# A change to a kernel

A Trainium2 kernel in Tile. Each change is traced through the code before it is run; then its result is given, and at the end why.

## The inputs

From the reference program:

~~~python
D_MODEL = 1024
BATCH = 1
SEQ = 256
DEPTH = 1
MEM_LEN = 256
D_MIX = D_MODEL
DSA_HEADS = 8
DSA_HEAD_DIM = 64
IDX_HEADS = 8
IDX_DIM = 32
TOPK_MAX = 256
Q_BLOCK = 128
GLA_HEADS = 4
GLA_DK = 64
GLA_DV = 128
GLA_GATE_RANK = 16
GLA_GATE_TEMP = 16.0
GLA_CHUNK = 64
ROPE_THETA = 500000.0
ROPE_FRACTION = 4
XATTN_HEADS = 4
XATTN_HEAD_DIM = D_MODEL // XATTN_HEADS
PEER_N_KEYS = 128
PEER_N_EXPERTS = PEER_N_KEYS * PEER_N_KEYS
PEER_HEADS = 8
PEER_D_KEY = 256
PEER_TOPK = 16
PEER_BLOCK = 128
LN_EPS = 1e-5
RMS_EPS = 1e-6
DEEPNORM_ALPHA = (2.0 * DEPTH) ** 0.25
DEEPNORM_BETA = (8.0 * DEPTH) ** -0.25
IN_SPLITS = (
    DSA_HEADS * DSA_HEAD_DIM,
    DSA_HEADS * DSA_HEAD_DIM,
    DSA_HEADS * DSA_HEAD_DIM,
    IDX_HEADS * IDX_DIM,
    IDX_DIM,
    IDX_HEADS,
    GLA_HEADS * GLA_DK,
    GLA_HEADS * GLA_DK,
    GLA_HEADS * GLA_DV,
    GLA_GATE_RANK,
    GLA_HEADS * GLA_DV,
)
IN_WIDTH = sum(IN_SPLITS)
kernel_name = "hybrid_dsa_gla_peer_deepnorm"
~~~

## The kernel

This version passes the check below. Parts that the changes do not touch are left out, as marked.

~~~python
import itertools
import math
from contextlib import ExitStack
import numpy as np
import concourse.bacc as _bacc
import concourse.bass as bass
import concourse.tile as _tile
from concourse import mybir
from concourse._compat import with_exitstack
from concourse.bass_utils import run_bass_kernel_spmd
FT = mybir.dt.float32
FR = mybir.dt.float32r
BF = mybir.dt.bfloat16
I32 = mybir.dt.int32
U32 = mybir.dt.uint32
AF = mybir.ActivationFunctionType
OP = mybir.AluOpType
AX = mybir.AxisListType
PSUM = bass.MemoryType.PSUM
S, DM = 256, 1024
CD = 640
CH, CG = CD // 2, DM - CD
NEG = -1.0e30
GONE = -3.0e38
QP = 0
ND = 18
UGB = 4
KV = (3, 5, 7, 8, 9)
KL = 1
UM = (3, 2, 4)
ALPHA = 2.0 ** 0.25
MAGIC = 12582912.0
TWO_PI_1 = 6.28125
# ... lines 34 to 36 left out
PI_LIM = 3.1415925
@with_exitstack
def kernel_body(ctx: ExitStack, tc, I, out):
    nc = tc.nc
    vec, act, pe, gp = nc.vector, nc.scalar, nc.tensor, nc.gpsimd
    ctxA, ctxB, ctxP, ctxH = [ExitStack() for _ in range(4)]
    consts = ctx.enter_context(tc.tile_pool(name="consts", bufs=1))
    keep = ctx.enter_context(tc.tile_pool(name="keep", bufs=2))
    gath = ctx.enter_context(tc.tile_pool(name="gath", bufs=5))
    ugat = ctx.enter_context(tc.tile_pool(name="ugat", bufs=3))
    wpool = ctxA.enter_context(tc.tile_pool(name="wpool", bufs=3))
    pers = ctxA.enter_context(tc.tile_pool(name="pers", bufs=1))
    work = ctxA.enter_context(tc.tile_pool(name="work", bufs=1))
    small = ctxA.enter_context(tc.tile_pool(name="small", bufs=2))
    pmm = ctxP.enter_context(tc.tile_pool(name="pmm", bufs=4, space=PSUM))
    psm = ctxP.enter_context(tc.tile_pool(name="psm", bufs=4, space=PSUM))
    def mmt(name="mm"):
        return pmm.tile([128, 512], FT, tag="mm", name=name)
    def smt(name="sm"):
        return psm.tile([128, 512], FT, tag="sm", name=name)
    def load(pool, name, shape, dt=FT, src=None, tag=None, eng=None):
        t = pool.tile(shape, dt, name=name, tag=tag or name)
        (eng or nc.sync).dma_start(out=t, in_=I[name] if src is None else src)
        return t
    def bcast_row(ap, n):
        return bass.AP(tensor=ap.tensor, offset=ap.offset, ap=[[0, 128], [1, n]])
    def wget(nm):
        if nm in first:
            return first.pop(nm)
        src = I[nm]
        t = wpool.tile([128, 8, 256], FT, tag="w", name="w")
        nc.sync.dma_start(out=t[:, :, :src.shape[2]], in_=src)
        return t
    xT = wpool.tile([128, 8, S], FT, tag="w", name="xT")
    w0 = wpool.tile([128, 8, 256], FT, tag="w", name="w0")
    for k in range(2):
        nc.sync.dma_start(out=xT[:, 4 * k:4 * k + 4], in_=I["xT"][:, 4 * k:4 * k + 4])
        nc.sync.dma_start(out=w0[:, 4 * k:4 * k + 4], in_=I["w0a"][:, 4 * k:4 * k + 4])
    first = {}
    first.update(w0a=w0, w0b=wget("w0b"))
    freq = load(pers, "freq", [128, 12])
    ident = load(consts, "ident", [128, 128])
    causn = load(pers, "causn", [128, 128])
    gup = load(pers, "gup", [16, 256])
    gbias = load(pers, "gbias", [128, 2])
    rst = load(pers, "rst", [128, 256])
    gmask = load(pers, "gmask", [128, 128], I32)
    ng = load(pers, "ng", [128, 128], src=bcast_row(I["ng"], 128))
    iot = load(consts, "iot", [128, 128])
    keysT = load(pers, "keysT", [128, 2, 128])
    kiT = pers.tile([128, S], FT, name="kiT")
    kT = pers.tile([128, 4, S], FT, name="kT")
    vD = pers.tile([128, 2, 512], FT, name="vD")
    xkT = pers.tile([128, 8, 256], FT, name="xkT")
    xv = pers.tile([128, 2, DM], FT, name="xv")
    attnz = pers.tile([128, 4, 128], FT, name="attnz")
    gp.memset(attnz, 0.0)
    state = [pers.tile([128, 2, 128], FT, name="st%d" % i) for i in range(3)]
    def rsqrt(dst, src, eps, n, small):
        a = small.tile([128, n], FT, tag="rsa%d" % n, name="rsa")
        y = small.tile([128, n], FT, tag="rsy%d" % n, name="rsy")
        t = small.tile([128, n], FT, tag="rst%d" % n, name="rst_")
        vec.tensor_scalar(a, src, float(eps), None, op0=OP.add)
        yi, ai = y.bitcast(I32), a.bitcast(I32)
        vec.tensor_scalar(yi, ai, 1, None, op0=OP.arith_shift_right)
        vec.tensor_scalar(yi, yi, -1, 0x5F3759DF, op0=OP.mult, op1=OP.add)
        for it in range(3):
            if n == 1:
                vec.scalar_tensor_tensor(t, y, a, y, op0=OP.mult, op1=OP.mult)
            else:
                vec.tensor_mul(t, y, y)
                vec.tensor_mul(t, t, a)
            vec.tensor_scalar(t, t, -0.5, 1.5, op0=OP.mult, op1=OP.add)
            vec.tensor_mul(dst if it == 2 else y, y, t)
    def norm_rows(row):
        gb = wpool.tile([128, 2, DM], FT, tag="w", name="ln")
        for i in range(2):
            nc.sync.dma_start(out=gb[:, i], in_=bcast_row(I["lnr"][row + i:row + i + 1, :], DM))
        return gb[:, 0], gb[:, 1]
    def layer_norm(r, gb, dst, small):
        st = small.tile([128, 2, 6], FT, tag="bn", name="bn")
        for i in range(2):
            vec.bn_stats(out=st[:, i], in_=r[:, i * 512:(i + 1) * 512])
        mv = small.tile([128, 2], FT, tag="mv", name="mv")
        vec.bn_aggr(out=mv, in_=st)
        rs = small.tile([128, 1], FT, tag="rs", name="rs")
        rsqrt(rs, mv[:, 1:2], 1e-5, 1, small)
        for i in range(2):
            js = slice(i * 512, (i + 1) * 512)
            vec.scalar_tensor_tensor(r[:, js], r[:, js], mv[:, 0:1], gb[0][:, js], op0=OP.subtract, op1=OP.mult)
            vec.scalar_tensor_tensor(dst[:, js], r[:, js], rs, gb[1][:, js], op0=OP.mult, op1=OP.add)
    def rotary(x, half, cs, sn, n):
        x1, x2 = x[:, :, 0:half], x[:, :, half:2 * half]
        cb = cs[:, None, :].to_broadcast([128, n, half])
        sb = sn[:, None, :].to_broadcast([128, n, half])
        t = [work.tile([128, n, half], FT, tag="ro%d%d" % (half, i), name="ro") for i in range(4)]
        vec.tensor_mul(t[0], x1, cb)
        vec.tensor_mul(t[1], x2, sb)
        vec.tensor_mul(t[2], x2, cb)
        vec.tensor_mul(t[3], x1, sb)
        vec.tensor_sub(x1, t[0], t[1])
        vec.tensor_add(x2, t[2], t[3])
    def softmax_rows(ps, scale, nh, nk, bias, p, h0, step=1):
        pv = ps[:, :nh * nk].rearrange("p (h s) -> p h s", h=nh)
        mx = small.tile([128, nh], FT, tag="mx%d" % nh, name="mx")
        nm = small.tile([128, nh], FT, tag="nm%d" % nh, name="nm")
        sm = small.tile([128, nh], FT, tag="sm%d" % nh, name="sm")
        if bias is not None:
            lm = work.tile([128, nh, nk], FT, tag="lm", name="lm")
            vec.tensor_tensor(lm, pv, bias[:, None, :nk].to_broadcast([128, nh, nk]), op=OP.add)
        else:
            lm = pv
        vec.tensor_reduce(out=mx, in_=lm, axis=AX.X, op=OP.max)
        vec.tensor_scalar(nm, mx, -scale, None, op0=OP.mult)
        for h in range(nh):
            act.activation(p[:, h0 + h * step, :nk], lm[:, h, :], AF.Exp, scale=scale, bias=nm[:, h:h + 1],
                           accum_out=sm[:, h:h + 1])
        vec.reciprocal(sm, sm)
        for h in range(nh):
            vec.tensor_scalar(p[:, h0 + h * step, :nk], p[:, h0 + h * step, :nk], sm[:, h:h + 1], None, op0=OP.mult)
    def split(src, n):
        hi = gath.tile([128, 4, n], FR, tag="gd", name="whi")
        lo = gath.tile([128, 4, n], FR, tag="gd", name="wlo")
        act.activation(hi, src, AF.Copy)
        vec.tensor_sub(lo, src, hi.bitcast(FT))
        return hi, lo
    def pair(name):
        return [wpool.tile([128, 8, S], FR, tag="sp", name=name + h, bufs=4) for h in "hl"]
    def split_to(x, cs, ts, src):
        act.activation(x[0][:, cs, ts], src, AF.Copy)
        vec.tensor_sub(x[1][:, cs, ts], src, x[0][:, cs, ts].bitcast(FT))
    def parts(a, b):
        return ((a[0], b[0]), (a[0], b[1]), (a[1], b[0]))
    def proj(xP, nms, ps):
        o = 0
        for nm in nms:
            w = wget(nm)
            n = I[nm].shape[2]
            for k in range(2):
                wp = split(w[:, 4 * k:4 * k + 4, :n], n)
                for b in range(2):
                    for c in range(4):
                        for m, (l, r) in enumerate(parts(xP, wp)):
                            pe.matmul(ps[b][:, o:o + n], lhsT=l[:, 4 * k + c, b * 128:(b + 1) * 128], rhs=r[:, c, :],
                                      start=(k == 0 and c == 0 and m == 0), stop=(k == 1 and c == 3 and m == 2))
            o += n
    def projT(nm, xP, ps):
        w = wget(nm)
        for k in range(2):
            wp = split(w[:, 4 * k:4 * k + 4, :], 256)
            products_T(wp[0], wp[1], xP, ps, k)
    def products_T(hi, lo, xP, ps, k):
        for e in range(2):
            for c in range(4):
                for m, (l, r) in enumerate(parts((hi, lo), xP)):
                    pe.matmul(ps[e][:, 0:S], lhsT=l[:, c, e * 128:(e + 1) * 128], rhs=r[:, 4 * k + c, :],
                              start=(k == 0 and c == 0 and m == 0), stop=(k == 1 and c == 3 and m == 2))
    def transpose8(src, x, b):
        for g in range(2):
            p = smt("tp")
            for i in range(4):
                c = 4 * g + i
                pe.transpose(p[:, i * 128:(i + 1) * 128], src[:, c * 128:(c + 1) * 128], ident)
            split_to(x, slice(4 * g, 4 * g + 4), TS[b], p.rearrange("p (c t) -> p c t", c=4))
    TS = [slice(0, 128), slice(128, 256)]
    B2 = range(2)
    def rr(*gens):
        gens = list(gens)
        while gens:
            for g in list(gens):
                if next(g, "end") == "end":
                    gens.remove(g)
            yield
    def two(fn):
        return rr(fn(0), fn(1))
    H2, PK = {}, {}
    V = [dict(), dict()]
    def angles(b):
        pos = load(small, "positions", [128, 1], I32, src=I["positions"][TS[b], :])
        cs = work.tile([128, 12], FT, tag="cs", name="cs", bufs=2)
        sn = work.tile([128, 12], FT, tag="sn", name="sn", bufs=2)
        pf = small.tile([128, 1], FT, tag="pf", name="pf")
        an = small.tile([128, 12], FT, tag="an", name="an")
        kk = small.tile([128, 12], FT, tag="kk", name="kk")
        vec.tensor_copy(pf, pos)
        vec.tensor_scalar(an, freq, pf, None, op0=OP.mult)
        vec.tensor_scalar(kk, an, 1.0 / (2.0 * math.pi), MAGIC, op0=OP.mult, op1=OP.add)
        vec.tensor_scalar(kk, kk, MAGIC, None, op0=OP.subtract)
        for cc in (TWO_PI_1, TWO_PI_2, TWO_PI_3):
            vec.scalar_tensor_tensor(an, kk, -cc, an, op0=OP.mult, op1=OP.add)
        vec.tensor_scalar(an, an, PI_LIM, -PI_LIM, op0=OP.min, op1=OP.max)
        act.activation(sn, an, AF.Sin)
        vec.scalar_tensor_tensor(an, an, -1.0, an, op0=OP.mult, op1=OP.max)
        vec.tensor_scalar(an, an, -1.0, math.pi / 2, op0=OP.mult, op1=OP.add)
        act.activation(cs, an, AF.Sin)
        V[b]["cs"], V[b]["sn"] = cs, sn
    def proj_in(nms, name, shape, n, bufs=2):
        ps = [mmt() for _ in B2]
        proj(xP, nms, ps)
        for b in B2:
            t = V[b][name]
            act.activation(t, ps[b][:, :n] if len(t.shape) == 2 else
                           ps[b][:, :n].rearrange("p (h d) -> p h d", d=t.shape[2]), AF.Copy)
    def index_keys(b):
        qi, ts = V[b]["qi"], TS[b]
        rotary(qi[:, :288].rearrange("p (h d) -> p h d", d=32), 4, V[b]["cs"][:, 8:12], V[b]["sn"][:, 8:12], 9)
        k4 = work.tile([128, 4, 32], FT, tag="k4", name="k4")
        vec.tensor_copy(k4, qi[:, None, 256:288].to_broadcast([128, 4, 32]))
        pt = smt("tp")
# ... lines 246 to 249 left out
        qiT = V[b]["qiT"] = work.tile([128, 2, 128], FT, tag="qiT", name="qiT", bufs=2)
        vec.tensor_copy(qiT, pt[:, 0:256].rearrange("p (a t) -> p a t", a=2))
        vec.tensor_copy(kiT[:, ts], pt[:, 256:384])
        glr = V[b]["glr"] = small.tile([16, 128], FT, tag="glr", name="glr")
        vec.tensor_copy(glr, pt[:16, 384:512])
    def index_select(b):
        ts, nk = TS[b], 128 * (b + 1)
        qiT, qi = V[b]["qiT"], V[b]["qi"]
        wi = small.tile([128, 8], FT, tag="wi", name="wi")
        vec.tensor_scalar(wi, qi[:, 288:296], 8 ** -0.5, None, op0=OP.mult)
        sc = V[b]["sc"] = work.tile([128, 256], FT, tag="sc", name="sc", bufs=2)
        for g in range(4):
# ... lines 262 to 266 left out
            rl = work.tile([128, 2, 256], FT, tag="rl", name="rl", bufs=2)
# ... lines 268 to 278 left out
        m8 = small.tile([128, 8], FT, tag="m8", name="m8")
# ... lines 280 to 288 left out
    def sparse_attention(b):
# ... lines 290 to 292 left out
        qT = work.tile([128, 4, 128], FT, tag="qT", name="qT", bufs=2)
        for i, dst in ((0, qT), (1, kT[:, :, ts])):
# ... lines 295 to 300 left out
        for gg in range(2):
            pp = work.tile([128, 4, 256], FT, tag="pp", name="pp", bufs=3)
# ... lines 303 to 311 left out
            for g in range(2):
# ... lines 313 to 317 left out
                pT = work.tile([128, 2, 2, 128], FT, tag="pT", name="pT", bufs=2)
# ... lines 319 to 328 left out
    def linear_attention(b):
        ts = TS[b]
        glr, gqk, gr, gv = V[b]["glr"], gqkT[:, :, ts], V[b]["gr"], V[b]["gv"]
# ... lines 332 to 335 left out
        gl = [work.tile([128, 4, 256], FT, tag="pp", name="gl", bufs=3) for _ in range(2)]
# ... lines 337 to 342 left out
        act.activation(za, za, AF.Exp, scale=-1.0)
        act.activation(za, za, AF.Ln, bias=1.0)
        vec.scalar_tensor_tensor(z, z, 0.0, za, op0=OP.min, op1=OP.subtract)
        bc = col(2).rearrange("p (a b c) -> p a b c", a=2, b=2)
        vec.tensor_tensor_scan(col(2), rst, col(0), 0.0, op0=OP.mult, op1=OP.add)
        bl = small.tile([128, 2, 2], FT, tag="bl", name="bl")
        vec.tensor_scalar(bl, bc[:, :, :, 63], 1.0 / 16, None, op0=OP.mult)
        dec = small.tile([128, 2, 2], FT, tag="dec", name="dec")
        act.activation(dec, bl, AF.Exp)
        e1, e2, e3 = [col(k).rearrange("p (a b c) -> p a b c", a=2, b=2) for k in (3, 4, 5)]
        act.activation(e1, bc, AF.Exp, scale=1.0 / 16)
        act.activation(e2, bc, AF.Exp, scale=-1.0 / 16)
# ... lines 355 to 359 left out
        qd = work.tile([128, 2, 128], FT, tag="qd", name="qd", bufs=2)
# ... lines 361 to 376 left out
        ket = work.tile([128, 2, 128], FT, tag="ket", name="ket")
# ... lines 378 to 415 left out
        sq = work.tile([128, 4, 128], FT, tag="rl", name="sq", bufs=2)
        ms = small.tile([128, 4], FT, tag="ms", name="ms")
# ... lines 418 to 420 left out
        rt = small.tile([128, 4], FT, tag="rr", name="rr")
        rsqrt(rt, ms, 1e-6, 4, small)
        yield
        yg = work.tile([128, 512], FT, tag="lm", name="yg")
# ... lines 425 to 427 left out
        sg = work.tile([128, 512], FT, tag="rl", name="sg", bufs=2)
        act.activation(sg, gr, AF.Exp, scale=-1.0)
        vec.tensor_scalar(sg, sg, 1.0, None, op0=OP.add)
# ... lines 431 to 433 left out
        pt = smt("tp")
# ... lines 435 to 438 left out
    def memory_keys():
# ... lines 440 to 449 left out
        for i in range(4):
# ... lines 451 to 454 left out
            yield
    def residual(xP_, nm, src, dst):
        for i in range(2):
            ps = [mmt() for _ in B2]
            proj(xP_, ["%s%d" % (nm, 2 * i), "%s%d" % (nm, 2 * i + 1)], ps)
            cs = slice(i * 512, (i + 1) * 512)
            for b in B2:
                vec.scalar_tensor_tensor(dst[b][:, cs], src[b][:, cs], ALPHA, ps[b], op0=OP.mult, op1=OP.add)
    def memory_attention(b):
        ts = TS[b]
        px = [None, None]
        for i in range(2):
            px[i] = work.tile([128, 4, 256], FT, tag="pp", name="px", bufs=3)
# ... lines 468 to 480 left out
            pT = work.tile([128, 2, 2, 128], FT, tag="pT", name="pT", bufs=2)
# ... lines 482 to 492 left out
    def pick(b, h0, n):
        ei, gt, sel = PK[b]["ei"], PK[b]["gt"], PK[b]["sel"]
        hs = slice(h0 * 16, (h0 + n) * 16)
        v = small.tile([128, n, 2, 16], FT, tag="v16", name="v16")
        ix = small.tile([128, n, 2, 16], U32, tag="i16", name="i16")
        ixf = small.tile([128, n, 2, 16], BF, tag="i16f", name="i16f")
        rows = [(S12[b, h0 + i][:, e, :], v[:, i, e, :], ix[:, i, e, :]) for i in range(n) for e in range(2)]
        yield from best16(rows, 3)
        act.copy(ixf, ix)
        cd = work.tile([128, n, 16, 16], FT, tag="lm", name="cd", bufs=1)
        for i in range(n):
            vec.tensor_tensor(cd[:, i], v[:, i, 0, :, None].to_broadcast([128, 16, 16]),
                              v[:, i, 1, None, :].to_broadcast([128, 16, 16]), op=OP.add)
        yield
        tv = small.tile([128, n, 16], FT, tag="tv", name="tv")
        tp = small.tile([128, n, 16], U32, tag="tpi", name="tpi")
        yield from best16([(cd[:, i].rearrange("p a b -> p (a b)"), tv[:, i], tp[:, i]) for i in range(n)], 2)
        ab = small.tile([128, 2, n * 16], U32, tag="ab", name="ab")
        abf = small.tile([128, 2, n * 16], BF, tag="abf", name="abf")
        tpf = tp.rearrange("p n r -> p (n r)")
        vec.tensor_scalar(ab[:, 0, :], tpf, 4, None, op0=OP.logical_shift_right)
        vec.tensor_scalar(ab[:, 1, :], tpf, 15, None, op0=OP.bitwise_and)
        act.copy(abf, ab)
        ohs = [work.tile([128, n, 16, 16], BF, tag="rl", name="oh", bufs=2) for _ in range(2)]
        for e in range(2):
            vec.tensor_tensor(ohs[e].rearrange("p n r c -> p (n r) c"),
                              abf[:, e, :, None].to_broadcast([128, n * 16, 16]),
                              iob[:, None, :].to_broadcast([128, n * 16, 16]), op=OP.is_equal)
            yield
        for e in range(2):
            for i in range(n):
                vec.tensor_tensor(ohs[e][:, i], ohs[e][:, i], ixf[:, i, e, None, :].to_broadcast([128, 16, 16]),
                                  op=OP.mult)
            yield
        for e in range(2):
            vec.tensor_reduce(out=sel[:, e, hs], in_=ohs[e].rearrange("p n r c -> p (n r) c"), axis=AX.X, op=OP.add)
            yield
        vec.scalar_tensor_tensor(ei[:, hs], sel[:, 0, hs], 128.0, sel[:, 1, hs], op0=OP.mult, op1=OP.add)
        nmx = small.tile([128, n], FT, tag="nmx", name="nmx")
        sm = small.tile([128, n], FT, tag="gsm", name="gsm")
        act.mul(nmx, tv[:, :, 0], -1.0)
        for i in range(n):
            h = h0 + i
            act.activation(gt[:, h * 16:(h + 1) * 16], tv[:, i], AF.Exp, bias=nmx[:, i:i + 1], accum_out=sm[:, i:i + 1])
        vec.reciprocal(sm, sm)
        gh = gt[:, hs].rearrange("p (n r) -> p n r", n=n)
        vec.tensor_tensor(gh, gh, sm[:, :, None].to_broadcast([128, n, 16]), op=OP.mult)
    def best16(rows, every):
        n = 0
        for k in range(2):
            ks = slice(8 * k, 8 * k + 8)
            for what in range(3 - k):
                for s, v, i in rows:
                    if what == 0:
                        vec.max(out=v[:, ks], in_=s)
                    elif what == 1:
                        vec.max_index(out=i[:, ks], in_max=v[:, ks], in_values=s)
                    else:
                        vec.match_replace(out=s, in_to_replace=v[:, ks], in_values=s, imm_value=GONE)
                    n += 1
                    if n % every == 0:
                        yield
    def picked(b):
        pt = smt("tp")
        for e in range(2):
            pe.transpose(pt[:, e * 128:(e + 1) * 128], PK[b]["sel"][:, e, :], ident)
        ixT = PK[b]["ixT"] = keep.tile([128, 128], FT, tag="ixT", name="ixT")
        nix = PK[b]["nix"] = keep.tile([128, 128], FT, tag="nix", name="nix")
        act.copy(ixT, pt[:, 0:128])
        act.mul(nix, pt[:, 128:256], -1.0)
    def take(g, n):
        for _ in range(n):
            next(g, None)
    def drain(*gens):
        for g in gens:
            for _ in g:
                pass
    xP = pair("xP")
    for k in range(2):
        split_to(xP, slice(4 * k, 4 * k + 4), slice(None), xT[:, 4 * k:4 * k + 4])
    for b in B2:
        V[b]["qi"] = work.tile([128, 312], FT, tag="qi", name="qi", bufs=2)
        V[b]["qk"] = work.tile([128, 16, 64], FT, tag="r1", name="qk", bufs=2)
        V[b]["gr"] = work.tile([128, 512], FT, tag="gr", name="gr", bufs=2)
        V[b]["gv"] = work.tile([128, 512], FT, tag="gv", name="gv", bufs=2)
        V[b]["v"] = vD[:, b, :]
        V[b]["q"], V[b]["k"] = V[b]["qk"][:, 0:8, :], V[b]["qk"][:, 8:16, :]
    proj_in(["w0a", "w0b"], "qi", None, 312)
    for b in B2:
        angles(b)
        index_keys(b)
    gqkT = work.tile([128, 4, S], FT, tag="gqk", name="gqkT")
    def proj_gqk():
        for i, nm in enumerate(("w4a", "w4b")):
            ps = [mmt(), mmt()]
            projT(nm, xP, ps)
            for e in range(2):
                act.copy(gqkT[:, 2 * i + e, :], ps[e][:, 0:S])
    sel2 = two(index_select)
    att = two(sparse_attention)
    gla = itertools.chain(linear_attention(0), linear_attention(1))
    proj_in(["w1a", "w1b"], "q", None, 512)
    take(sel2, 1)
    proj_in(["w2a", "w2b"], "k", None, 512)
    take(sel2, 1)
    proj_gqk()
    proj_in(["w3a", "w3b"], "v", None, 512)
    drain(sel2)
    xb = [load(work, "x", [128, DM], src=I["x"][TS[b], :], tag="xb%d" % b) for b in B2]
    yP = pair("yP")
    take(att, 1)
    proj_in(["w6a", "w6b"], "gv", None, 512)
    take(att, 1)
    proj_in(["w5a", "w5b"], "gr", None, 512)
    mk = memory_keys()
    for i in range(12):
        take(att, 1)
        take(gla, 1)
        take(mk, i in KV)
    drain(att, gla)
    r1 = [work.tile([128, DM], FT, tag="r1", name="r1", bufs=2) for _ in B2]
    gb = norm_rows(0)
    residual(yP, "wo", xb, r1)
    h1 = [work.tile([128, DM], FT, tag="xb%d" % b, name="h1") for b in B2]
    hP = pair("hP")
    take(mk, KL)
    for b in B2:
        layer_norm(r1[b], gb, h1[b], small)
        transpose8(h1[b], hP, b)
        take(mk, 1)
    drain(mk)
    xqT = wpool.tile([128, 8, S], FT, tag="sp", name="xqT", bufs=4)
    for i in range(4):
        ps = [mmt(), mmt()]
        projT("xq%d" % i, hP, ps)
        for e in range(2):
            act.copy(xqT[:, 2 * i + e, :], ps[e][:, 0:S])
    oP = pair("oP")
    drain(two(memory_attention))
    r2 = [work.tile([128, DM], FT, tag="r1", name="r2", bufs=2) for _ in B2]
    gb = norm_rows(2)
    residual(oP, "xo", h1, r2)
    h2P = pair("h2P")
    for b in B2:
        H2[b] = keep.tile([128, DM], FT, tag="h2", name="h2")
        layer_norm(r2[b], gb, H2[b], small)
        transpose8(H2[b], h2P, b)
    ctxP.close()
    pacc = ctx.enter_context(tc.tile_pool(name="pacc", bufs=1, space=PSUM))
    pwb = ctx.enter_context(tc.tile_pool(name="pwb", bufs=3, space=PSUM))
    ph2 = ctxH.enter_context(tc.tile_pool(name="ph2", bufs=1, space=PSUM))
    pmm = ctxP.enter_context(tc.tile_pool(name="pqm", bufs=2, space=PSUM))
    psm = pwb
    for b in B2:
        PK[b] = dict(ei=keep.tile([128, 128], I32, tag="ei", name="ei"),
                     gt=keep.tile([128, 128], FT, tag="gt", name="gt"),
                     wt=keep.tile([128, 128], FT, tag="wt", name="wt"),
                     dots=keep.tile([128, 128], FT, tag="dots", name="dots"),
                     sel=work.tile([128, 2, 128], FT, tag="qi", name="sel", bufs=2))
    S12 = {}
    s1b = [[work.tile([128, 4, 2, 128], FT, tag=t, name="s1b", bufs=n) for t, n in (("pp", 3), u)]
           for u in (("xb0", 1), ("xb1", 1))]
    def query(h):
        ps = [mmt(), mmt()]
        w = wget("pq%d" % h)
        for k in range(2):
            wp = wpool.tile([128, 2, 4, 256], FR, tag="sp", name="wp", bufs=4)
            act.activation(wp[:, 0], w[:, 4 * k:4 * k + 4], AF.Copy)
            (gp if 1 <= h <= QP else vec).tensor_sub(wp[:, 1], w[:, 4 * k:4 * k + 4], wp[:, 0].bitcast(FT))
            products_T(wp[:, 0], wp[:, 1], h2P, ps, k)
        pqT = work.tile([128, 2, S], FT, tag="gr", name="pqT", bufs=2)
        for e in range(2):
            act.copy(pqT[:, e, :], ps[e][:, 0:S])
        for b in B2:
            p = smt("ks")
            for e in range(2):
                pe.matmul(p[:, e * 128:(e + 1) * 128], lhsT=pqT[:, e, TS[b]], rhs=keysT[:, e, :],
                          start=True, stop=True)
            S12[b, h] = s1b[b][h // 4][:, h % 4]
            act.copy(S12[b, h], p[:, 0:256].rearrange("p (e n) -> p e n", e=2))
    junk = consts.tile([128, DM], BF, name="junk")
    def down(b):
        ei, dots, wt, gt = [PK[b][k] for k in ("ei", "dots", "wt", "gt")]
        hp = ph2.tile([128, DM], FT, tag="h2p", name="h2p")
        for c in range(2):
            act.copy(hp[:, c * 512:(c + 1) * 512], H2[b][:, c * 512:(c + 1) * 512])
        for k in range(128):
            g = gath.tile([128, DM], FT, tag="gd", name="gd")
            gp.indirect_dma_start(out=g, out_offset=None, in_=I["dn"],
                                  in_offset=bass.IndirectOffsetOnAxis(ap=ei[:, k:k + 1], axis=0))
            vec.tensor_tensor_reduce(out=junk, in0=g, in1=hp, scale=1.0, scalar=0.0, op0=OP.mult, op1=OP.add,
                                     accum_out=dots[:, k:k + 1])
            if k % 16 == 15:
                hs = slice(k - 15, k + 1)
                act.activation(wt[:, hs], dots[:, hs], AF.Gelu)
                vec.tensor_mul(wt[:, hs], wt[:, hs], gt[:, hs])
            yield
    def up_row(b, k, pool):
        g = pool.tile([128, CG], FT, tag="gu", name="gu")
        gp.indirect_dma_start(out=g, out_offset=None, in_=I["upg"],
                              in_offset=bass.IndirectOffsetOnAxis(ap=PK[b]["ei"][:, k:k + 1], axis=0))
        return g
    yg0 = pacc.tile([128, CG], FT, name="yg0")
    def up_rows_pe(b):
        for k in range(128):
            g = up_row(b, k, ugat)
            d = ugat.tile([128, 128], FT, tag="dg", name="dg")
            act.activation(d, ident, AF.Copy, scale=PK[b]["wt"][:, k:k + 1])
            pe.matmul(yg0, lhsT=d, rhs=g, start=(k == 0), stop=(k == 127))
            yield
    gd0, gd1, gu0 = down(0), down(1), up_rows_pe(0)
    iob = small.tile([128, 16], BF, tag="iob", name="iob", bufs=1)
    act.copy(iob, iot[:, 0:16])
    query(0)
    query(1)
    drain(pick(0, 0, 2))
    query(2)
    query(3)
    for i in range(1, 8):
        if i < 3:
            query(2 * i + 2)
            query(2 * i + 3)
        for j, _ in enumerate(pick(i // 4, 2 * (i % 4), 2)):
            take(gd0, j < ND)
            take(gu0, i > 1 and j % UM[0] < UM[1])
        if i == 3:
            picked(0)
    picked(1)
    drain(gd0)
    ctxP.close()
    ctxA.close()
    big = ctxB.enter_context(tc.tile_pool(name="big", bufs=1))
    ust = ctxB.enter_context(tc.tile_pool(name="ust", bufs=2))
    ugb = ctxB.enter_context(tc.tile_pool(name="ugb", bufs=UGB))
    sml = ctxB.enter_context(tc.tile_pool(name="sml", bufs=3))
    W = big.tile([128, 128, S], FT, name="W")
    yg1 = big.tile([128, CG], FT, name="yg1")
    def second_keys(b, g):
        nix = PK[b]["nix"]
        o = W[:, :, b * 128 + 4 * g:b * 128 + 4 * g + 4]
        for j in range(4):
            t = 4 * g + j
            act.activation(o[:, :, j], iot, AF.Abs, bias=nix[:, t:t + 1])
        act.activation(o, o, AF.Relu, scale=-1.0, bias=1.0)
    def weights(b):
        ixT = PK[b]["ixT"]
        pt = smt("tr")
        pe.transpose(pt[:, 0:128], PK[b]["wt"], ident)
        wT = sml.tile([128, 128], FT, tag="wT", name="wT", bufs=1)
        vec.tensor_copy(wT, pt[:, 0:128])
        yield
        for t0 in range(0, 128, 4):
            p = smt("wb")
            if b == 0:
                second_keys(0, t0 // 4)
            for j in range(4):
                t = t0 + j
                a = sml.tile([128, 128], FT, tag="oa", name="oa", bufs=6)
                vec.tensor_scalar(a, iot, ixT[:, t:t + 1], wT[:, t:t + 1], op0=OP.is_equal, op1=OP.mult)
                pe.matmul(p[:, j * 128:(j + 1) * 128], lhsT=W[:, :, b * 128 + t], rhs=a, start=True, stop=True)
            act.activation(W[:, :, b * 128 + t0:b * 128 + t0 + 4], p.rearrange("p (j i) -> p i j", j=4), AF.Copy)
            yield
    def up_rows_dve(b):
        wt = PK[b]["wt"]
        for k in range(128):
            g = up_row(b, k, ugb)
            if k == 0:
                vec.tensor_scalar(yg1, g, wt[:, 0:1], None, op0=OP.mult)
            else:
                vec.scalar_tensor_tensor(yg1, g, wt[:, k:k + 1], yg1, op0=OP.mult, op1=OP.add)
            yield
    gw = weights(0)
    take(gw, 1)
    for k, _ in enumerate(gd1):
        take(gu0, k % UM[2] == 0)
        if k % 4 == 0:
            take(gw, 1)
            second_keys(1, k // 4)
    drain(gw)
    for _ in weights(1):
        take(gu0, 1)
    drain(gu0)
    ctxH.close()
    pyy = ctxB.enter_context(tc.tile_pool(name="pyy", bufs=1, space=PSUM))
    py = [[pyy.tile([128, CH], FT, name="py%d%d" % (b, i)) for i in B2] for b in B2]
    def up_dense():
        for q in range(64):
            wh = ust.tile([128, 2, S], FR, tag="wh", name="wh")
            wl = ust.tile([128, 2, S], FR, tag="wl", name="wl")
            ws = W[:, 2 * q:2 * q + 2, :]
            act.activation(wh, ws, AF.Copy)
            vec.tensor_sub(wl, ws, wh.bitcast(FT))
            for e in range(2):
                u = gath.tile([128, DM], FT, tag="gd", name="u")[:, :CD]
                uh = ust.tile([128, CD], FR, tag="uh", name="uh", bufs=3)
                ul = ust.tile([128, CD], FR, tag="ul", name="ul", bufs=3)
                nc.sync.dma_start(out=u, in_=I["upd"][2 * q + e])
                act.activation(uh, u, AF.Copy)
                vec.tensor_sub(ul, u, uh.bitcast(FT))
                for b in range(2):
                    for i, (l, r) in enumerate(((wh, uh), (wh, ul), (wl, uh))):
                        for c in range(2):
                            pe.matmul(py[b][c], lhsT=l[:, e, TS[b]], rhs=r[:, c * CH:(c + 1) * CH],
                                      start=(q == 0 and e == 0 and i == 0), stop=(q == 63 and e == 1 and i == 2))
            yield
    gr = up_rows_dve(1)
    for _ in up_dense():
        take(gr, 2)
    gb = [gath.tile([128, DM], FT, tag="gd", name="ln") for _ in B2]
    for i in B2:
        nc.scalar.dma_start(out=gb[i], in_=bcast_row(I["lnr"][4 + i:5 + i, :], DM))
    for b in range(2):
        r3 = gath.tile([128, DM], FT, tag="gd", name="r3")
        h2 = H2[b]
        for c in range(2):
            cs = slice(c * CH, (c + 1) * CH)
            vec.scalar_tensor_tensor(r3[:, cs], h2[:, cs], ALPHA, py[b][c], op0=OP.mult, op1=OP.add)
        vec.scalar_tensor_tensor(r3[:, CD:], h2[:, CD:], ALPHA, (yg0, yg1)[b], op0=OP.mult, op1=OP.add)
        layer_norm(r3, gb, r3, sml)
        for i in range(2):
            js = slice(i * 512, (i + 1) * 512)
            nc.sync.dma_start(out=out[b * 128:(b + 1) * 128, js], in_=r3[:, js])
    ctxB.close()
def _chunk(w, cols):
    return np.ascontiguousarray(w[:, cols].reshape(8, 128, -1).transpose(1, 0, 2))
def _consts():
    r = np.arange(128)
    c = {}
    c["ident"] = np.eye(128, dtype=np.float32)
    c["causn"] = np.where(r[None, :] <= r[:, None], 0.0, NEG).astype(np.float32)
    c["gmask"] = ((r[:, None] <= r[None, :]) & (r[:, None] // 64 == r[None, :] // 64)).astype(np.int32)
# ... lines 824 to 828 left out
    c["rst"] = rst
    c["iot"] = np.ascontiguousarray(np.broadcast_to(np.arange(128, dtype=np.float32), (128, 128)))
    return c
def kernel(x, positions, mem, w_in, gla_gate_up, gla_gate_bias, gla_norm_g, w_out,
# ... lines 833 to 835 left out
    A = lambda a: np.ascontiguousarray(np.asarray(a))
    win = A(w_in)[0]
    R = lambda a, b: np.arange(a, b)
    a = dict(_consts())
    a["x"] = A(x)[0]
    a["xT"] = _chunk(a["x"].T, slice(None))
    a["positions"] = A(positions).reshape(S, 1)
    a["memT"] = _chunk(A(mem)[0].T, slice(None))
    a["w0a"] = _chunk(win, R(1536, 1792))
    a["w0b"] = _chunk(win, np.concatenate([R(1792, 1832), R(2856, 2872)]))
# ... lines 846 to 855 left out
    a["ng"] = A(gla_norm_g)
    a["keysT"] = A(np.stack([A(peer_sub_keys_1)[0].T, A(peer_sub_keys_2)[0].T], axis=1))
    a["dn"] = A(peer_expert_down)[0]
    up = A(peer_expert_up)[0]
# ... lines 860 to 863 left out
    I = {n: nc.dram_tensor(n, v.shape, mybir.dt.from_np(v.dtype), kind="ExternalInput").ap() for n, v in a.items()}
    out = nc.dram_tensor("out_0_dram", (S, DM), FT, kind="ExternalOutput").ap()
# ... lines 866 to 870 left out
~~~

## The check

Each version is built for the chip and then run in the instruction-level simulator with its race detector on. The run must end, and the outputs must be finite and agree with the reference within bounds. A version can fail by a data race, a semaphore race, a deadlock, NaN or inf, wrong values, a read of memory that it has not written, or a refusal by the build. The simulator fills memory that was never written with NaN and refuses most reads of bytes that still belong to an earlier tile. Tile gives a tile its slot at its first write; tiles of one tag take their slots in the order in which the code first writes them, while other ready work may be reordered; a deadlock over slots is found when the kernel is built.

## Change 1, to the kernel above

~~~diff
--- before.py
+++ after.py
@@ -18,16 +18,18 @@
 AX = mybir.AxisListType
 PSUM = bass.MemoryType.PSUM
 S, DM = 256, 1024
-CD = 640
+CD = 576
 CH, CG = CD // 2, DM - CD
 NEG = -1.0e30
 GONE = -3.0e38
 QP = 0
 ND = 18
+LAG = 1
 UGB = 4
+NA = 0
 KV = (3, 5, 7, 8, 9)
 KL = 1
-UM = (3, 2, 4)
+UM = (1,1,5)
 ALPHA = 2.0 ** 0.25
 MAGIC = 12582912.0
 TWO_PI_1 = 6.28125
@@ -113,10 +115,11 @@
         for i in range(2):
             nc.sync.dma_start(out=gb[:, i], in_=bcast_row(I["lnr"][row + i:row + i + 1, :], DM))
         return gb[:, 0], gb[:, 1]
-    def layer_norm(r, gb, dst, small):
-        st = small.tile([128, 2, 6], FT, tag="bn", name="bn")
-        for i in range(2):
-            vec.bn_stats(out=st[:, i], in_=r[:, i * 512:(i + 1) * 512])
+    def layer_norm(r, gb, dst, small, ends=(0, 512, DM)):
+        n = len(ends) - 1
+        st = small.tile([128, n, 6], FT, tag="bn%d" % n, name="bn")
+        for i in range(n - 1, -1, -1):
+            vec.bn_stats(out=st[:, i], in_=r[:, ends[i]:ends[i + 1]])
         mv = small.tile([128, 2], FT, tag="mv", name="mv")
         vec.bn_aggr(out=mv, in_=st)
         rs = small.tile([128, 1], FT, tag="rs", name="rs")
@@ -191,13 +194,16 @@
                 for m, (l, r) in enumerate(parts((hi, lo), xP)):
                     pe.matmul(ps[e][:, 0:S], lhsT=l[:, c, e * 128:(e + 1) * 128], rhs=r[:, 4 * k + c, :],
                               start=(k == 0 and c == 0 and m == 0), stop=(k == 1 and c == 3 and m == 2))
-    def transpose8(src, x, b):
+    def transpose8(src, x, b, full=None):
         for g in range(2):
             p = smt("tp")
             for i in range(4):
                 c = 4 * g + i
                 pe.transpose(p[:, i * 128:(i + 1) * 128], src[:, c * 128:(c + 1) * 128], ident)
-            split_to(x, slice(4 * g, 4 * g + 4), TS[b], p.rearrange("p (c t) -> p c t", c=4))
+            pv = p.rearrange("p (c t) -> p c t", c=4)
+            if full is not None:
+                act.copy(full[:, 4 * g:4 * g + 4, :], pv)
+            split_to(x, slice(4 * g, 4 * g + 4), TS[b], pv)
     TS = [slice(0, 128), slice(128, 256)]
     B2 = range(2)
     def rr(*gens):
@@ -559,6 +565,9 @@
         ixT = PK[b]["ixT"] = keep.tile([128, 128], FT, tag="ixT", name="ixT")
         nix = PK[b]["nix"] = keep.tile([128, 128], FT, tag="nix", name="nix")
         act.copy(ixT, pt[:, 0:128])
+        if b == 0:
+            PK[b]["nx1"] = keep.tile([128, 128], FT, tag="nx1", name="nx1", bufs=1)
+            act.mul(PK[b]["nx1"], pt[:, 0:128], -1.0)
         act.mul(nix, pt[:, 128:256], -1.0)
     def take(g, n):
         for _ in range(n):
@@ -633,10 +642,13 @@
     gb = norm_rows(2)
     residual(oP, "xo", h1, r2)
     h2P = pair("h2P")
+    h2T = [None, None]
+    wq0 = wget("pq0")
     for b in B2:
         H2[b] = keep.tile([128, DM], FT, tag="h2", name="h2")
         layer_norm(r2[b], gb, H2[b], small)
-        transpose8(H2[b], h2P, b)
+        h2T[b] = work.tile([128, 8, 128], FT, tag=("gqk", "pp")[b], name="h2T", bufs=(1, 3)[b])
+        transpose8(H2[b], h2P, b, h2T[b])
     ctxP.close()
     pacc = ctx.enter_context(tc.tile_pool(name="pacc", bufs=1, space=PSUM))
     pwb = ctx.enter_context(tc.tile_pool(name="pwb", bufs=3, space=PSUM))
@@ -652,6 +664,21 @@
     S12 = {}
     s1b = [[work.tile([128, 4, 2, 128], FT, tag=t, name="s1b", bufs=n) for t, n in (("pp", 3), u)]
            for u in (("xb0", 1), ("xb1", 1))]
+    def query0(b):
+        ps = smt("q0")
+        for e in range(2):
+            for c in range(8):
+                pe.matmul(ps[:, e * 128:(e + 1) * 128], lhsT=wq0[:, c, e * 128:(e + 1) * 128], rhs=h2T[b][:, c, :],
+                          start=(c == 0), stop=(c == 7))
+        pqT = work.tile([128, 2, 128], FT, tag="gr", name="pqT", bufs=2)
+        act.copy(pqT, ps[:, 0:256].rearrange("p (e t) -> p e t", e=2))
+        key_products(b, 0, pqT)
+    def key_products(b, h, pqT):
+        p = smt("ks")
+        for e in range(2):
+            pe.matmul(p[:, e * 128:(e + 1) * 128], lhsT=pqT[:, e, :], rhs=keysT[:, e, :], start=True, stop=True)
+        S12[b, h] = s1b[b][h // 4][:, h % 4]
+        act.copy(S12[b, h], p[:, 0:256].rearrange("p (e n) -> p e n", e=2))
     def query(h):
         ps = [mmt(), mmt()]
         w = wget("pq%d" % h)
@@ -664,12 +691,7 @@
         for e in range(2):
             act.copy(pqT[:, e, :], ps[e][:, 0:S])
         for b in B2:
-            p = smt("ks")
-            for e in range(2):
-                pe.matmul(p[:, e * 128:(e + 1) * 128], lhsT=pqT[:, e, TS[b]], rhs=keysT[:, e, :],
-                          start=True, stop=True)
-            S12[b, h] = s1b[b][h // 4][:, h % 4]
-            act.copy(S12[b, h], p[:, 0:256].rearrange("p (e n) -> p e n", e=2))
+            key_products(b, h, pqT[:, :, TS[b]])
     junk = consts.tile([128, DM], BF, name="junk")
     def down(b):
         ei, dots, wt, gt = [PK[b][k] for k in ("ei", "dots", "wt", "gt")]
@@ -694,27 +716,36 @@
         return g
     yg0 = pacc.tile([128, CG], FT, name="yg0")
     def up_rows_pe(b):
-        for k in range(128):
-            g = up_row(b, k, ugat)
-            d = ugat.tile([128, 128], FT, tag="dg", name="dg")
-            act.activation(d, ident, AF.Copy, scale=PK[b]["wt"][:, k:k + 1])
-            pe.matmul(yg0, lhsT=d, rhs=g, start=(k == 0), stop=(k == 127))
+        rows = []
+        for k in range(128 + LAG):
+            if k < 128:
+                rows.append(up_row(b, k, ugat))
+            if k >= LAG:
+                j = k - LAG
+                d = ugat.tile([128, 128], FT, tag="dg", name="dg")
+                act.activation(d, ident, AF.Copy, scale=PK[b]["wt"][:, j:j + 1])
+                pe.matmul(yg0, lhsT=d, rhs=rows[j], start=(j == 0), stop=(j == 127))
             yield
     gd0, gd1, gu0 = down(0), down(1), up_rows_pe(0)
     iob = small.tile([128, 16], BF, tag="iob", name="iob", bufs=1)
     act.copy(iob, iot[:, 0:16])
-    query(0)
-    query(1)
-    drain(pick(0, 0, 2))
-    query(2)
-    query(3)
-    for i in range(1, 8):
-        if i < 3:
-            query(2 * i + 2)
-            query(2 * i + 3)
-        for j, _ in enumerate(pick(i // 4, 2 * (i % 4), 2)):
-            take(gd0, j < ND)
-            take(gu0, i > 1 and j % UM[0] < UM[1])
+    query0(0)
+    drain(pick(0, 0, 1))
+    query0(1)
+    todo = ((0, 1, 2), (0, 3, 2), (0, 5, 2), (0, 7, 1), (1, 0, 2), (1, 2, 2), (1, 4, 2), (1, 6, 2))
+    nq, nd, nu = 1, 0, 0
+    for i, (b, h, n) in enumerate(todo):
+        for nq in range(nq, min(8, 2 * i + 4)):
+            query(nq)
+        nq = min(8, 2 * i + 4)
+        ready = 16 * h if b == 0 else 128
+        for j, _ in enumerate(pick(b, h, n)):
+            if j < ND and nd < ready:
+                take(gd0, 1)
+                nd += 1
+            if nu < nd // 16 * 16 and j % UM[0] < UM[1]:
+                take(gu0, 1)
+                nu += 1
         if i == 3:
             picked(0)
     picked(1)
@@ -740,18 +771,29 @@
         pe.transpose(pt[:, 0:128], PK[b]["wt"], ident)
         wT = sml.tile([128, 128], FT, tag="wT", name="wT", bufs=1)
         vec.tensor_copy(wT, pt[:, 0:128])
-        yield
-        for t0 in range(0, 128, 4):
-            p = smt("wb")
-            if b == 0:
-                second_keys(0, t0 // 4)
-            for j in range(4):
-                t = t0 + j
-                a = sml.tile([128, 128], FT, tag="oa", name="oa", bufs=6)
-                vec.tensor_scalar(a, iot, ixT[:, t:t + 1], wT[:, t:t + 1], op0=OP.is_equal, op1=OP.mult)
-                pe.matmul(p[:, j * 128:(j + 1) * 128], lhsT=W[:, :, b * 128 + t], rhs=a, start=True, stop=True)
-            act.activation(W[:, :, b * 128 + t0:b * 128 + t0 + 4], p.rearrange("p (j i) -> p i j", j=4), AF.Copy)
-            yield
+        if b == 0:
+            for g in range(2):
+                second_keys(0, g)
+        ps = {}
+        for g in range(33):
+            if b == 0 and g < 30:
+                second_keys(0, g + 2)
+            if g < 32:
+                ps[g] = smt("wb")
+                for j in range(4):
+                    t = 4 * g + j
+                    a = sml.tile([128, 128], FT, tag="oa", name="oa", bufs=6)
+                    if b == 0 and j < NA:
+                        act.activation(a, iot, AF.Abs, bias=PK[b]["nx1"][:, t:t + 1])
+                        act.activation(a, a, AF.Relu, scale=-1.0, bias=1.0)
+                        act.activation(a, a, AF.Copy, scale=wT[:, t:t + 1])
+                    else:
+                        vec.tensor_scalar(a, iot, ixT[:, t:t + 1], wT[:, t:t + 1], op0=OP.is_equal, op1=OP.mult)
+                    pe.matmul(ps[g][:, j * 128:(j + 1) * 128], lhsT=W[:, :, b * 128 + t], rhs=a, start=True, stop=True)
+                    yield
+            if g:
+                t0 = b * 128 + 4 * (g - 1)
+                act.activation(W[:, :, t0:t0 + 4], ps[g - 1].rearrange("p (j i) -> p i j", j=4), AF.Copy)
     def up_rows_dve(b):
         wt = PK[b]["wt"]
         for k in range(128):
@@ -762,21 +804,26 @@
                 vec.scalar_tensor_tensor(yg1, g, wt[:, k:k + 1], yg1, op0=OP.mult, op1=OP.add)
             yield
     gw = weights(0)
-    take(gw, 1)
     for k, _ in enumerate(gd1):
         take(gu0, k % UM[2] == 0)
-        if k % 4 == 0:
-            take(gw, 1)
+        take(gw, 1)
+        if k % 4 == 2:
             second_keys(1, k // 4)
     drain(gw)
-    for _ in weights(1):
-        take(gu0, 1)
+    for k, _ in enumerate(weights(1)):
+        pass
     drain(gu0)
     ctxH.close()
     pyy = ctxB.enter_context(tc.tile_pool(name="pyy", bufs=1, space=PSUM))
     py = [[pyy.tile([128, CH], FT, name="py%d%d" % (b, i)) for i in B2] for b in B2]
+    def up_products(b, q, e, wh, wl, uh, ul):
+        for i, (l, r) in enumerate(((wh, uh), (wh, ul), (wl, uh))):
+            for c in range(2):
+                pe.matmul(py[b][c], lhsT=l[:, e, TS[b]], rhs=r[:, c * CH:(c + 1) * CH],
+                          start=(q == 0 and e == 0 and i == 0), stop=(q == 63 and e == 1 and i == 2))
     def up_dense():
         for q in range(64):
+            us = []
             wh = ust.tile([128, 2, S], FR, tag="wh", name="wh")
             wl = ust.tile([128, 2, S], FR, tag="wl", name="wl")
             ws = W[:, 2 * q:2 * q + 2, :]
@@ -789,11 +836,14 @@
                 nc.sync.dma_start(out=u, in_=I["upd"][2 * q + e])
                 act.activation(uh, u, AF.Copy)
                 vec.tensor_sub(ul, u, uh.bitcast(FT))
-                for b in range(2):
-                    for i, (l, r) in enumerate(((wh, uh), (wh, ul), (wl, uh))):
-                        for c in range(2):
-                            pe.matmul(py[b][c], lhsT=l[:, e, TS[b]], rhs=r[:, c * CH:(c + 1) * CH],
-                                      start=(q == 0 and e == 0 and i == 0), stop=(q == 63 and e == 1 and i == 2))
+                us.append((uh, ul))
+                if q < 63:
+                    for b in B2:
+                        up_products(b, q, e, wh, wl, *us[e])
+            if q == 63:
+                for b in B2:
+                    for e in B2:
+                        up_products(b, q, e, wh, wl, *us[e])
             yield
     gr = up_rows_dve(1)
     for _ in up_dense():
@@ -801,17 +851,16 @@
     gb = [gath.tile([128, DM], FT, tag="gd", name="ln") for _ in B2]
     for i in B2:
         nc.scalar.dma_start(out=gb[i], in_=bcast_row(I["lnr"][4 + i:5 + i, :], DM))
-    for b in range(2):
-        r3 = gath.tile([128, DM], FT, tag="gd", name="r3")
-        h2 = H2[b]
+    r3 = [gath.tile([128, DM], FT, tag="gd", name="r3") for _ in B2]
+    for b in B2:
+        vec.scalar_tensor_tensor(r3[b][:, CD:], H2[b][:, CD:], ALPHA, (yg0, yg1)[b], op0=OP.mult, op1=OP.add)
         for c in range(2):
             cs = slice(c * CH, (c + 1) * CH)
-            vec.scalar_tensor_tensor(r3[:, cs], h2[:, cs], ALPHA, py[b][c], op0=OP.mult, op1=OP.add)
-        vec.scalar_tensor_tensor(r3[:, CD:], h2[:, CD:], ALPHA, (yg0, yg1)[b], op0=OP.mult, op1=OP.add)
-        layer_norm(r3, gb, r3, sml)
+            vec.scalar_tensor_tensor(r3[b][:, cs], H2[b][:, cs], ALPHA, py[b][c], op0=OP.mult, op1=OP.add)
+        layer_norm(r3[b], gb, r3[b], sml, (0, CH, CD, DM))
         for i in range(2):
             js = slice(i * 512, (i + 1) * 512)
-            nc.sync.dma_start(out=out[b * 128:(b + 1) * 128, js], in_=r3[:, js])
+            nc.sync.dma_start(out=out[b * 128:(b + 1) * 128, js], in_=r3[b][:, js])
     ctxB.close()
 def _chunk(w, cols):
     return np.ascontiguousarray(w[:, cols].reshape(8, 128, -1).transpose(1, 0, 2))
~~~

### Trace

1. Hunks in order.
- Constants: `CD` 640→576, so `CH`=288 and `CG`=448; `LAG=1`, `NA=0`, `UM=(1,1,5)`.
- `layer_norm`: takes `ends`; tag `bn%d`, statistics in reverse order.
- `transpose8`: optional fp32 copy into `full`.
- `picked`: new tile `nx1` in `keep`.
- Before `ctxP.close()`: `wq0` (tag "w"), `h2T` (tags "gqk", "pp").
- `query0`/`key_products`: head 0 per batch in fp32, PSUM tag "sm", SBUF tag "gr".
- `up_rows_pe`: its matmul trails its gather by one row.
- Pick loop: `todo`, with `nq`, `nd`, `nu`.
- `weights`: yields per column, evacuates one group late.
- gd1 loop: new cadence. `up_products`: q=63 batch-major. Tail: two `r3` tiles, three statistics ranges.

2. SBUF in the last phase, bytes per partition: consts 3072; keep 14848 (nx1 512 included); gath 5·4096=20480; ugat 3·(1792+512)=6912; W 131072 plus yg1 1792; ust 8192+6·2304=22016; ugb 4·1792=7168; sml about 512+3072+768=4352. The sum is 211712, against 212992 for 208 KiB, the usable size the Trainium skill gives as approximate. The old total by the same count is about 210592. It fits by about 1,200. In the first phase growth is 512 (nx1) + 768 (ugat), since `h2T` sits in existing 4096-byte slots; summing the visible tiles gives roughly 211.8 thousand bytes, also under, though unprinted lines could hold more.

3. Does `h2T` starve a tag? `h2T[0]` is [128,8,128] fp32 = 4096 bytes, the size of `gqkT`, whose readers (`linear_attention`) are drained earlier. "pp" has 3 slots: `h2T[1]`, `s1b[0][0]` and `s1b[1][0]` make exactly three, after the `px` tiles. `query0(1)` writes `s1b[1][0]` from an evacuated PSUM tile while `h2T[1]` has its own slot. No wait goes backwards.

4. Tag "w" has 3 slots. First writes run: `ln` rows, xo0..xo3, then pq0. `ln` keeps one slot until the second `layer_norm`; the xo weights rotate through the other two and finish in `residual`. `wq0` is last read by `query0(1)`, written before `query(1)` asks for a slot. Neither `pick(0,0,1)` nor the transposes ask for "w". The left-out `kernel` lines hold pq0's shape, but `products_T` already used its 256 columns.

5. `query0`: output [128,128] per e, lhsT `wq0[:, c, e*128:...]` and rhs `h2T[b][:, c, :]`, both fp32 SBUF. The e=1 start clears bits for the whole bank; could that damage e=0? The e=0 group has ended at c=7 before e=1 begins, and the clear removes bits, not data, as the Trainium skill's PSUM page states. The copy `ps[:, 0:256]` follows both. `key_products` gets [128,2,128] from either caller.

6. Pick loop by hand. `drain(pick(0,0,1))` fills head 0, columns 0:16. i=0: queries 1,2,3, pick heads 1,2, ready=16. i=1: queries 4,5, heads 3,4, ready=48, and heads 0..2 are finished. i=2: queries 6,7, heads 5,6, ready=80. i=3: no query, head 7, ready=112; then `picked(0)` with all eight heads selected. i=4..7: batch 1 heads 0..7, ready=128. `range(nq, ...)` is evaluated before `nq` is rebound, and `nq` is then set explicitly. Every S12 key exists, (0,0) and (1,0) from `query0`.

7. Could `down(0)` read an unwritten `ei` or `gt`? `nd < ready` bounds k to finished heads; the GELU at k=15 needs `gt[:, 0:16]`, written in the drained first pick. With `nu < nd // 16 * 16`, nu=0 starts only once the sixteenth `next` has computed `wt[:, 0:16]`. At trip nu the matmul uses column nu-1, already covered. `drain(gd0)` finishes the rest before the gd1 loop takes more rows.

8. `up_rows_pe` trips: k=0 gathers row 0 only; k=1 gathers row 1 and multiplies row 0; k=128 multiplies row 127 with stop. Two "gu" tiles are live out of 3. `drain(gu0)` reaches trip 128. `yg0` is 448 fp32, 1792 bytes, within its own bank. Before that, banks are 1+3+2+2=8; later 1+3+4=8.

9. `weights(0)`: the first `next` writes wT, second keys for groups 0,1, then 2; tile ps[0] and column 0. Group g gets keys two ahead; g=29 writes group 31, so all 32 are covered. At g=1 ps[1] is filled, then ps[0] evacuated into columns 0..3, whose readers were the ps[0] matmuls; two "sm" banks live of three. The 128 takes stop at g=31, j=3. Are ps[30] and ps[31] lost? `drain(gw)` resumes: g=31 evacuates ps[30], g=32 evacuates ps[31]. For b=1, t0 begins at 128. `second_keys(1, k // 4)` at k=2,6,...,126 yields groups 0..31 before `weights(1)`. The NA branch never runs.

10. The removed `take(gu0, 1)` in the `weights(1)` loop only moves rows to the drain. wT has one slot; the first generator is exhausted before the second writes it.

11. `up_dense`: `us` is reset each q. For q=0, `us[e]` exists after the append; start is once per (b,c) bank. At q=63 per b the order is e=0, e=1, and stop falls on e=1, i=2. Both uh/ul pairs live fit bufs=3; wh and wl are shared. FR matmuls have N=288 in one bank. Widths of `upd` and `upg` are set in left-out lines, so whether they follow `CD` is unprinted.

12. Tail: gd slots hold two `ln` and two `r3`, four of five. `r3[b]` columns 576:1024, 0:288, 288:576 cover the row before statistics. Ranges are 288, 288, 448, each under the 512 used before. Would unequal lengths give a wrong mean? The aggregation would have to weight by count; six numbers per range leave room for counts with means and squared sums, but the Trainium skill does not say. The reverse order only changes which entry is written first; all three precede `bn_aggr`. This remains a residual risk, not a shown fault.

13. `picked`: nx1 is written by ScalarE from columns 0:128 of the finished transpose, and its only reader is disabled by NA=0. `transpose8`'s extra copy reads the same bank as `split_to`; accesses there are tracked by Tile within the tile.

14. Weighing: no printed line produces a fault. The riskiest new access is the one-group-late overwrite of W, closed by `drain(gw)` and the matmul readers preceding each evacuation. Unequal `bn_stats` ranges, the narrow SBUF margin and unprinted host shapes are the remaining doubts. The forecast is a pass.

Verdict before the run: it passes the check (chance of passing: 84 in 100).

### Result

The version passed the check.

## Why change 1 passed

A near version read memory that it had not written, or went out of bounds:

~~~text
RuntimeError: Attempt to read data for sbuf tensor ei_3208 (id: 400) accessed memory that's uninitialized
~~~

From that version to this one:

~~~diff
--- before.py
+++ after.py
@@ -734,12 +734,17 @@
     query0(1)
     todo = ((0, 1, 2), (0, 3, 2), (0, 5, 2), (0, 7, 1), (1, 0, 2), (1, 2, 2), (1, 4, 2), (1, 6, 2))
-    nq = 1
+    nq, nd, nu = 1, 0, 0
     for i, (b, h, n) in enumerate(todo):
         for nq in range(nq, min(8, 2 * i + 4)):
             query(nq)
         nq = min(8, 2 * i + 4)
+        ready = 16 * h if b == 0 else 128
         for j, _ in enumerate(pick(b, h, n)):
-            take(gd0, j < ND)
-            take(gu0, i > 1 and j % UM[0] < UM[1])
+            if j < ND and nd < ready:
+                take(gd0, 1)
+                nd += 1
+            if nu < nd // 16 * 16 and j % UM[0] < UM[1]:
+                take(gu0, 1)
+                nu += 1
         if i == 3:
             picked(0)
~~~

The easiest place to break is `down(0)` running ahead of `pick`: row k gathers through `ei[:, k:k + 1]`, and `pick` writes `ei[:, hs]` only after its last yield. `drain(pick(0, 0, 1))` finishes head 0 alone, so 16 columns exist.

The next pick covers heads 1 and 2 and yields 18 times: 6 from the first `best16`, 1 after `cd`, 5 from the second, and 6 from the one-hot stages. The near version's `take(gd0, j < ND)` with `ND = 18` therefore takes 18 rows, and k=16 and k=17 read `ei` columns not yet written. The message names an `ei` tile as uninitialized but not the column; k=16 is likely the first.

Here `nd < ready`, with `ready = 16 * h`, stops at 16 rows in that trip, then bounds later trips at 48, 80 and 112. `nu < nd // 16 * 16` likewise keeps `up_rows_pe` on finished columns of `wt`.

The earlier passing kernel also had `take(gd0, j < ND)`; there `drain(pick(0, 0, 2))` left 32 columns before the first 18 takes. The deciding rule, that a version can fail by a read of memory that it has not written, comes from the check; the counts come from the code. The simulator pass says nothing about the chip, where this was not run.

The trace in hindsight. The forecast was right. Step 7 decided it: it tied `nd < ready` to the finished heads and `nu` to the computed columns of `wt`, which is what the near version lacked. Step 14 nevertheless named the overwrite of `W` as the riskiest access.

Step 2 could not total the first phase because of left-out lines, step 11 left the host widths of `upd` and `upg` open, and step 12 left the unequal `bn_stats` ranges open. The result settles all three for the build and the simulator only.

To carry over. When a change splits or shortens the first unit of work that feeds a generator running ahead, count the yields of each trip against the columns finished by then. A fixed quota that was safe after two heads can overrun after one.
